# A change to a kernel

A Trainium2 kernel in raw Bass. Each change is traced through the code before it is run; then its result is given, and at the end why.

## The inputs

From the reference program:

~~~python
D_MODEL = 1024
BATCH = 1
SEQ = 256
DEPTH = 1
N_HEADS = 8
QK_NOPE_DIM = 64
QK_ROPE_DIM = 32
V_HEAD_DIM = 64
Q_LORA_RANK = 256
KV_LORA_RANK = 128
ATTN_WIDTH = N_HEADS * V_HEAD_DIM
CONV_WIDTH = 512
CONV_K = 3
N_BRANCH = 2
BRANCH_WIDTH = 512
D_FF = 2816
N_SUB = 3
ROPE_THETA = 10000.0
Q_BLOCK = 128
EPS = 1e-6
IN_COLS = Q_LORA_RANK + KV_LORA_RANK + QK_ROPE_DIM + 3 * CONV_WIDTH + N_BRANCH * D_MODEL
GRID_W = 64
HEAD_DIM_A = 128
N_Q_HEADS_A = 8
N_KV_HEADS_A = 2
HEAD_DIM_B = 64
N_HEADS_PER_DIL = 4
DIL_PAIRS = ((128, 1), (512, 4), (2048, 16))
N_HEADS_B = N_HEADS_PER_DIL * len(DIL_PAIRS)
BAND_BLOCK = 64
N_REL_BUCKETS = 32
REL_MAX_DIST = 1024
D_FF_2 = 4 * D_MODEL
D_PLE = 256
NORM_EPS = 1e-6
NEG_INF = -1e30
SPLIT_SIZES = (
    N_Q_HEADS_A * HEAD_DIM_A,
    N_KV_HEADS_A * HEAD_DIM_A,
    N_KV_HEADS_A * HEAD_DIM_A,
    N_HEADS_B * HEAD_DIM_B,
    N_HEADS_B * HEAD_DIM_B,
    N_HEADS_B * HEAD_DIM_B,
    D_MODEL,
    D_MODEL,
)
def setup_inputs(seed=0):
    out = dict(first_inputs(seed))
    for name, value in second_inputs(seed + 1).items():
        if name != "x":
            out[name + "_2"] = value
    return out
def setup_inputs(seed=0):
    import zlib
    import numpy as np
    out = dict(_drawn_inputs(seed))
    spreads = {}
    factors = {'b_ada': 2.871,
     'q_a_norm': 8.0,
     'kv_a_norm': 8.0,
     'q_norm_nope': 8.0,
     'k_norm_nope': 8.0,
     'q_norm_rope': 8.0,
     'k_norm_rope': 8.0,
     'norm_mix_g_2': 7.644,
     'b_gate_2': 21.684,
     'q_norm_g_2': 8.0,
     'k_norm_g_2': 8.0,
     'norm_ple_g_2': 200.0,
     'norm_mlp_g_2': 5.835,
     'p_2': 3.428,
     'w_ple_gate_2': 4.888,
     'w_ple_2': 3.437}
    for name, (base, spread) in spreads.items():
        noise = np.random.default_rng([zlib.crc32(name.encode()), seed]).standard_normal(out[name].shape)
        drawn = base * np.exp(spread * noise) if base else spread * noise
        out[name] = __import__('jax').numpy.asarray(drawn.astype(out[name].dtype))
    for name, factor in factors.items():
        out[name] = (out[name] * factor).astype(out[name].dtype)
    return out
~~~

## The kernel

This version passes the check below. Parts that the changes do not touch are left out, as marked.

~~~python
from contextlib import ExitStack
import concourse.bass as bass
from concourse import mybir
F32 = mybir.dt.float32
F32R = mybir.dt.float32r
I32 = mybir.dt.int32
ALU = mybir.AluOpType
ACT = mybir.ActivationFunctionType
AX = mybir.AxisListType
P = 128
S = 256
T = S // P
D = 1024
KD = D // P
N = 512
EPS = 1e-6
UNIT = 4 * N
SLOTS = 3
D_FF = 2816
FG = 256
GROUPS = D_FF // FG
D_FF_2 = 4096
GROUPS_2 = D_FF_2 // N
H = 8
NOPE, ROPE = 64, 32
QK = NOPE + ROPE
# ... lines 27 to 30 left out
HA, HKV, DA = 8, 2, 128
HB, DB, NG = 4, 64, 3
A_SCALE = float(DA) ** -0.5
B_SCALE = float(DB) ** -0.5
# ... lines 35 to 37 left out
SPAN = 512
# ... lines 39 to 48 left out
U_C0, U_XV, U_GC, U_GB, U_UQ, U_UKV, U_GATE = 33, 35, 37, 39, 41, 42, 43
U_BRC, U_BRA, U_WO = 51, 53, 55
# ... lines 51 to 58 stand in the diff
COLS = {}
_n = 0
for _name, _w in (("b_ada", ADA), ("norm_w", 3 * KD), ("q_a", 2), ("kv_a", 1), ("conv", 12), ("mix", KD),
# ... lines 62 to 75 left out
RS_SCALE = -8192.0
def build(nc, A, out):
    ctx = ExitStack()
    with ctx:
        def sb(name, shape, dt=F32):
            return ctx.enter_context(nc.sbuf_tensor(name, shape, dt))
        signals = {}
        def sig(name):
            if name not in signals:
                signals[name] = ctx.enter_context(nc.semaphore(name))
            return signals[name]
# ... lines 87 to 93 left out
        ident = sb("ident", [P, P])
# ... lines 95 to 108 left out
        qk_gain = sb("qk_gain", [P, 1])
        arena = sb("arena", [P, 19968])
# ... lines 111 to 124 left out
        hid = shaped(sp.take(T * N), "p (t n) -> p t n", t=T)
# ... lines 126 to 134 left out
        YP = ctx.enter_context(nc.psum_tensor("YP", [P, 4 * N], F32))
        GP = ctx.enter_context(nc.psum_tensor("GP", [P, 2 * N], F32))
        TP = ctx.enter_context(nc.psum_tensor("TP", [P, 2 * N], F32))
        def bank(ps, n):
            return ps[:, n * N:(n + 1) * N]
        def pair(ps, n=0):
            return ps[:, n * N:(n + 2) * N].rearrange("p (t n) -> p t n", t=2)
        def x_bank(phase, k):
# ... lines 143 to 148 stand in the diff
        def part(n):
            return slice(n * N, (n + 1) * N)
        def tok(t):
            return slice(t * P, (t + 1) * P)
# ... lines 153 to 168 left out
        w_hi, w_lo, w_used = sig("unit_hi"), sig("unit_lo"), sig("unit_used")
# ... lines 170 to 172 left out
        def col(name, k=0, n=1):
            a = COLS[name][0] + k
            return cols[:, a:a + n]
# ... lines 176 to 179 left out
        bias_dram = nc.dram_tensor("bias_scratch", [P, HB * NG * SPAN], F32, kind="Internal").ap()
# ... lines 181 to 185 left out
        hidT = two(0, 4)
        cT = two(0, 3)
        oT, ocT = two(0, 4), two(2048, 4)
        obT, mT2 = two(0, 2), two(0, 8)
        pT = two(2048, 2)
        mT = (hT_hi, hT_lo)
# ... lines 192 to 194 left out
        QKN = sp.take(2 * T * H * QK)
        Qn = shaped(QKN[:, 0:T * H * QK], "p (t h d) -> p t h d", t=T, h=H)
        Kn = shaped(QKN[:, T * H * QK:], "p (t h d) -> p t h d", t=T, h=H)
        merged = shaped(QKN[:, 0:T * D], "p (t d) -> p t d", t=T)
        QT = shaped(sp.take(H * S), "p (h s) -> p h s", h=H)
        KT = shaped(sp.take(H * S), "p (h s) -> p h s", h=H)
# ... lines 201 to 206 left out
        oc = shaped(xv.rearrange("p t n -> p (t n)"), "p (k s) -> p k s", k=4)
        gb = shaped(sp.take(T * N), "p (t n) -> p t n", t=T)
        c_late = gb.rearrange("p t n -> p (t n)")
        gates = shaped(sp.take(T * 2 * D), "p (t n) -> p t n", t=T)
        On = shaped(sp.take(T * N), "p (t n) -> p t n", t=T)
        uT = shaped(sp.take(4 * (S + 2)), "p (k s) -> p k s", k=4)
        c_at = sp.at
        c_act = arena[:, c_at:c_at + D]
# ... lines 215 to 217 left out
        gated = shaped(uT.rearrange("p k s -> p (k s)")[:, 0:T * N], "p (t n) -> p t n", t=T)
# ... lines 219 to 344 left out
        def _(pe):
            def passes(out_ap, xT, k, t, slot, at, width, start, stop):
                tok = slice(t * P, (t + 1) * P)
                hi, lo = whi[:, slot, at:at + width], wlo[:, slot, at:at + width]
                nc.tensor.matmul(out_ap, xT[0][:, k, tok], hi, start=start, stop=False)
                nc.tensor.matmul(out_ap, xT[0][:, k, tok], lo, start=False, stop=False)
                return nc.tensor.matmul(out_ap, xT[1][:, k, tok], hi, start=False, stop=stop)
            def project(u, xT, nk, outs, width=N, each=None):
                for k in range(nk):
                    if k % 4 == 0:
                        pe.wait_ge(w_lo, u + k // 4 + 1)
                    if each is not None:
                        pe.wait_ge(sig(each[0]), each[1] + k + 1)
                    for t in range(T):
                        last = passes(outs[t][:, 0:width], xT, k, t, (u + k // 4) % SLOTS, (k % 4) * N, width,
                                      k == 0, k == nk - 1)
                    if k % 4 == 3:
                        last.then_inc(w_used, 1)
# ... lines 363 to 407 left out
            def spread_gate(sub, half, ps):
                pe.wait_ge(sig("diag"), KD * (sub + 1))
                pe.wait_ge(sig("ones_set"), 1)
                for k in range(4):
                    last = nc.tensor.matmul(ps[:, k * P:(k + 1) * P], ones[:, :], diag[:, 4 * half + k, :],
                                            start=True, stop=True)
                last.then_inc(sig("gate_spread"), 1)
# ... lines 415 to 428 left out
            def project_tiles(u, xT, nk, outs, phase=None, at=None):
                for t in range(T):
                    for k in range(nk):
                        if t == 0 and k % 4 == 0:
                            pe.wait_ge(w_lo, u + k // 4 + 1)
                        if t == T - 1 and k == at:
                            turn_tile(phase, 0)
                        last = passes(outs[t], xT, k, t, (u + k // 4) % SLOTS, k % 4 * N, N, k == 0, k == nk - 1)
                        if t == T - 1 and k % 4 == 3:
                            last.then_inc(w_used, 1)
                    if t == 0:
                        last.then_inc(sig("y_part"), 1)
# ... lines 441 to 443 left out
            def swiglu(f, u0):
# ... lines 445 to 523 left out
                pe.wait_ge(hidT_ready, past + GROUPS)
# ... lines 525 to 551 left out
            pe.wait_ge(sig("gate_row"), 2)
# ... lines 553 to 573 left out
            pe.wait_ge(w_lo, U_UQ + 1)
            s = U_UQ % SLOTS
            for t in range(T):
                for k in range(2):
                    passes(bank(YP, 2 + t), cT, k, t, s, k * N, N, k == 0, k == 1)
# ... lines 579 to 584 stand in the diff
            for t in range(T):
                last = passes(bank(YP, t), cT, 2, t, U_UKV % SLOTS, 0, N, True, True)
# ... lines 587 to 590 left out
            for k in range(4):
                for t in range(T):
                    last = nc.tensor.transpose(TP[:, k * S + t * P:k * S + (t + 1) * P],
# ... lines 594 to 606 stand in the diff
                        if m == at:
# ... lines 608 to 613 left out
                    if k % 4 == 0:
                        pe.wait_ge(w_lo, u + 1)
                    for t in range(T):
                        last = passes(bank(YP, t), xT, k, t, u % SLOTS, k % 4 * N, N, k == 0, k == nk - 1)
                    if k % 4 == 3:
# ... lines 619 to 646 stand in the diff
                    pe.wait_ge(sig("pT_copied"), h - 1)
                for j in range(3):
                    c = (h % 2) * N + j * P
                    last = nc.tensor.transpose(TP[:, c:c + P], probs[:, h % 2, j * P:(j + 1) * P],
                                               ident[:, :])
# ... lines 652 to 657 stand in the diff
                    pe.wait_ge(sig("o_set"), h - 1)
                o = YP[:, (2 + h % 2) * N:(2 + h % 2) * N + P]
                pT_ = probsT[:, h % 2]
                v = V[:, :, h * NOPE:(h + 1) * NOPE]
                nc.tensor.matmul(o[:, 0:64], pT_[:, 0:P], v[:, 0], start=True, stop=True)
# ... lines 663 to 702 stand in the diff
            project(U_QA + 2, x_hl, KD, T01)
            project(U_ZB, x_hl, KD, G01)
# ... lines 705 to 707 left out
            def chunk_of(u, k):
                if k % 4 == 0:
                    pe.wait_ge(w_lo, u + k // 4 + 1)
# ... lines 711 to 714 left out
            def more_chunks(a, b):
                for m in range(a, b):
# ... lines 717 to 724 left out
                    else:
                        if m == 8:
                            pe.wait_ge(w_lo, U_ZBH + 1)
# ... lines 728 to 850 left out
            for half in range(2):
# ... lines 852 to 858 left out
                for k in range(4 * half, 4 * half + 4):
                    if k % 4 == 0:
                        pe.wait_ge(w_lo, U_WO2 + half + 1)
                    pe.wait_ge(sig("mT2"), k + 1)
                    for t in range(T):
                        last = passes(bank(GP, t), mT2, k, t, (U_WO2 + half) % SLOTS, k % 4 * N, N,
# ... lines 865 to 871 stand in the diff
                        continue
                    pe.wait_ge(w_lo, v + 1)
                    for j in range(4):
                        k = 4 * half + j
                        for t in range(T):
# ... lines 877 to 891 stand in the diff
            def ff_units(c):
# ... lines 893 to 901 left out
            pe.wait_ge(w_lo, U_PLE + 1)
            for t, n in by_half:
                if n:
                    pe.wait_ge(sig("ple_copied"), t + 1)
                for k in range(2):
                    last = passes(bank(GP, t), pT, k, t, U_PLE % SLOTS, (2 * k + n) * N, N, k == 0, k == 1)
                if (t, n) == by_half[-1]:
# ... lines 909 to 915 stand in the diff
            project_tiles(U_PGATE + 2, x_hl, KD, [bank(YP, 2), bank(YP, 3)])
        @block.scalar
        def _(act):
            def hi(q, slot):
# ... lines 920 to 923 left out
                nc.scalar.activation(whi[:, slot, :], raw[:, slot, :], ACT.Copy).then_inc(w_hi, 1)
            def his(a, b):
                for v in range(a, b):
                    hi(v // SLOTS, v % SLOTS)
# ... lines 928 to 931 left out
            def left(phase, t):
                act.wait_ge(sig("x_rs"), T * phase + t + 1)
                nc.scalar.activation(xn[:, t, part(0)], x[:, t, part(0)], ACT.Identity, scale=xs[:, 3, t:t + 1])\
                    .then_inc(sig(f"x_left{t}"), 1)
# ... lines 936 to 939 left out
            def shifted(phase, t, ks):
                act.wait_ge(sig("mod_ready"), phase)
                for k in ks:
                    act.wait_ge(sig(f"turned{t}"), turned(phase, t, k))
                    nc.scalar.activation(hy[:, k, tok(t)], x_bank(phase, k)[:, tok(t)], ACT.Identity,
                                         bias=mod[:, 24 * phase + k:24 * phase + k + 1], scale=modA[:, k:k + 1])\
                        .then_inc(sig(f"hy_ready{t}"), 1)
                    if k in ACT_HI[t]:
                        act.wait_ge(sig(f"hy_ready{t}"), ready(phase, t, k))
                        nc.scalar.activation(hT_hi[:, k, tok(t)], hy[:, k, tok(t)], ACT.Copy)\
                            .then_inc(sig(f"h_hi{t}"), 1)
            def gained(phase, t, gain, ks=range(KD)):
                for k in ks:
                    act.wait_ge(sig(f"turned{t}"), turned(phase, t, k))
                    nc.scalar.activation(hT_hi[:, k, tok(t)], x_bank(phase, k)[:, tok(t)], ACT.Identity,
                                         scale=col(gain, k)).then_inc(sig(f"h_hi{t}"), 1)
# ... lines 956 to 961 left out
            def gate_copy(sub, half, ps):
                act.wait_ge(sig("gate_spread"), 2 * sub + half + 1)
                nc.scalar.activation(gate_b[:, half * N:(half + 1) * N], ps[:, 0:N], ACT.Copy)\
                    .then_inc(sig("gate_row"), 1)
            def copy(dst, src, name):
                nc.scalar.activation(dst, src, ACT.Copy).then_inc(sig(name), 1)
# ... lines 968 to 1105 left out
            for k in range(3):
                nc.scalar.activation(cT[0][:, k, :], TP[:, k * S:(k + 1) * S], ACT.Identity,
                                     scale=col("q_a", k) if k < 2 else col("kv_a"))\
                    .then_inc(sig("cT_hi"), 1)
# ... lines 1110 to 1125 stand in the diff
            nc.scalar.activation(sqk[:, :, :, :], Kn[:, :, :, 0:NOPE], ACT.Square).then_inc(sig("sq_qk"), 1)
            act.wait_ge(w_used, U_UKV + 1)
            copy(V[:, :, :], pair(YP), "v_in")
            his(45, 47)
            act.wait_ge(w_used, U_GATE + 2)
            act.wait_ge(sig("bias_row_stored"), 16)
# ... lines 1132 to 1154 stand in the diff
                act.wait_ge(sig("m_ready"), h + 1)
                nc.scalar.activation(probs[:, h % 2, 0:P], probs[:, h % 2, 0:P], ACT.Exp,
                                     bias=nm[:, 2 * (h % 2):2 * (h % 2) + 1], scale=MLA_SCALE,
                                     accum_out=den[:, 2 * (h % 2):2 * (h % 2) + 1])
                nc.scalar.activation(probs[:, h % 2, P:384], probs[:, h % 2, P:384], ACT.Exp,
# ... lines 1160 to 1172 stand in the diff
                copy(probsT[:, h % 2, :], bank(TP, h % 2)[:, 0:384], "pT_copied")
# ... lines 1174 to 1202 stand in the diff
            gained(3, 1, "mix", range(4))
# ... lines 1204 to 1228 left out
            def a_copy(r):
                act.wait_ge(sig("a_turned"), r + 1)
                if r < 5:
                    dst = KaT[:, :, :] if r == 4 else QaT[:, 2 * r:2 * r + 2, :]
                else:
                    dst = (QbT if r < 8 else KbT)[:, 2 * ((r - 5) % 3):2 * ((r - 5) % 3) + 2, :]
                nc.scalar.activation(dst, bank(TP, r % 2).rearrange("p (h s) -> p h s", h=2), ACT.Copy,
                                     scale=B_SCALE if 5 <= r < 8 else 1.0).then_inc(sig("aT_copied"), 1)
# ... lines 1237 to 1314 left out
            act.dma_start(gain_row[:, :], A["final_g"].partition_broadcast(P)).then_inc(sig("last_loaded"), 16)
# ... lines 1316 to 1326 stand in the diff
                unit_at(v + 3, m)
# ... lines 1328 to 1357 left out
            for i, (t, n) in enumerate(by_half):
# ... lines 1359 to 1362 left out
                nc.scalar.activation(psig[:, t, n * N:(n + 1) * N], bank(YP, 2 * n + t), ACT.Sigmoid,
                                     scale=xs[:, 3, t:t + 1]).then_inc(sig("pgate"), 1)
# ... lines 1365 to 1368 left out
        def _(dve):
            steps = [0]
            def link(ins):
                steps[0] += 1
                ins.then_inc(sig("dve_step"), 1)
                dve.wait_ge(sig("dve_step"), steps[0])
            def step(ins):
                steps[0] += 1
                ins.then_inc(sig("dve_step"), 1)
# ... lines 1378 to 1383 left out
            def los(a, b):
                for v in range(a, b):
                    lo(v // SLOTS, v % SLOTS)
# ... lines 1387 to 1437 left out
            def right(phase, t, both=False):
                if both:
                    nc.vector.tensor_scalar(xn[:, t, part(0)], x[:, t, part(0)], xs[:, 3, t:t + 1], None, ALU.mult)\
                        .then_inc(sig(f"x_left{t}"), 1)
                nc.vector.tensor_scalar(xn[:, t, part(1)], x[:, t, part(1)], xs[:, 3, t:t + 1], None, ALU.mult)\
                    .then_inc(sig(f"x_right{t}"), 1)
# ... lines 1444 to 1455 left out
            def split(phase, t, ks):
                for k in ks:
                    hi_, lo_ = hT_hi[:, k, tok(t)], hT_lo[:, k, tok(t)]
                    if k in ACT_HI[t]:
                        dve.wait_ge(sig(f"h_hi{t}"), hi_count(phase, t, k))
                    else:
                        dve.wait_ge(sig(f"hy_ready{t}"), ready(phase, t, k))
                        link(nc.vector.tensor_copy(hi_, hy[:, k, tok(t)]))
                    nc.vector.tensor_tensor(lo_, hy[:, k, tok(t)], hi_.bitcast(F32), ALU.subtract)\
                        .then_inc(sig(f"h{t}"), 1)
# ... lines 1466 to 1471 left out
            def scaled_lo(name, ready, base, ps, dst, n, gain, first=0):
                for k in range(first, n):
                    dve.wait_ge(sig(ready), base + k - k % 2 + 2)
                    src = ps[:, k * S:(k + 1) * S]
                    if gain is None:
                        ins = nc.vector.tensor_tensor(dst[1][:, k, :], src, dst[0][:, k, :].bitcast(F32), ALU.subtract)
                    else:
                        ins = nc.vector.scalar_tensor_tensor(dst[1][:, k, :], src, col(gain, k),
                                                             dst[0][:, k, :].bitcast(F32), ALU.mult, ALU.subtract)
                    ins.then_inc(sig(name), 1)
# ... lines 1482 to 1639 left out
            def ada_some(a, b):
                for n in range(a, b):
                    r = n - ADA_RING3
                    ada_block(r % RING, (ADA_RING3 - ADA_FIRST) // RING4 + r // RING, mod[:, n:n + 1])
# ... lines 1644 to 1657 left out
            def first_lo_piece(i):
# ... lines 1659 to 1664 left out
                nc.vector.tensor_tensor(wlo[:, 0, c], raw[:, 0, c], whi[:, 0, c].bitcast(F32), ALU.subtract)\
                    .then_inc(sig("first_wlo") if i < FIRST - 1 else w_lo, 1)
# ... lines 1667 to 1695 left out
            for j, (a, w) in enumerate(parts):
                for t in range(T):
                    ins = nc.vector.tensor_tensor_reduce(
# ... lines 1699 to 1714 left out
            for k in range(3):
                gain = col("q_a", k) if k < 2 else col("kv_a")
# ... lines 1717 to 1722 stand in the diff
            link(nc.vector.tensor_tensor(krot[:, 0], kr, tables[:, 1, 0], ALU.mult))
            link(nc.vector.tensor_tensor(krot[:, 1, :, 0:16], kr[:, :, 16:32], tables[:, 1, 1, :, 0:16], ALU.mult))
            link(nc.vector.tensor_tensor(krot[:, 1, :, 16:32], kr[:, :, 0:16], tables[:, 1, 1, :, 16:32], ALU.mult))
# ... lines 1726 to 1737 stand in the diff
            los(44, 45)
            dve.wait_ge(sig("sq_qk"), 2)
            for t in range(T):
                step(nc.vector.tensor_reduce(st[:, t * H:(t + 1) * H], sqq[:, t, :, 0:NOPE], AX.X, ALU.add))
                step(nc.vector.tensor_reduce(st[:, 16 + t * H:16 + (t + 1) * H], sqk[:, t, :, :], AX.X, ALU.add))
                step(nc.vector.tensor_reduce(st[:, 32 + t * H:32 + (t + 1) * H], sqq[:, t, :, NOPE:QK], AX.X, ALU.add))
            los(45, 46)
            settle()
# ... lines 1746 to 1752 stand in the diff
            nc.vector.tensor_tensor(Kn[:, :, :, 0:NOPE], Kn[:, :, :, 0:NOPE], per_head(16, NOPE), ALU.mult)\
                .then_inc(sig("qk_ready"), 1)
            qr = Qn[:, :, :, NOPE:QK]
            link(nc.vector.tensor_tensor(qr, qr, per_head(32, ROPE), ALU.mult))
            def over_heads(u_, a, b):
                return tables[:, 0, u_, :, a:b].unsqueeze(2).to_broadcast([P, T, H, b - a])
            link(nc.vector.tensor_tensor(ropa[:, :, :, :], qr, over_heads(0, 0, ROPE), ALU.mult))
# ... lines 1760 to 1774 stand in the diff
                nc.vector.tensor_tensor(oc[:, k, :], oc[:, k, :], TP[:, k * S:(k + 1) * S], ALU.mult)\
                    .then_inc(sig("oc"), 1)
            los(48, 50)
            for k in range(4):
# ... lines 1779 to 1785 stand in the diff
                    dve.wait_ge(sig("causal_loaded"), 16)
# ... lines 1787 to 1796 left out
            def heads_out(h):
# ... lines 1798 to 1800 left out
                for t in range(T):
                    a = (2 + h % 2) * N + t * 64
                    ins = nc.vector.tensor_scalar(On[:, t, h * 64:(h + 1) * 64], YP[:, a:a + 64],
                                                  rden[:, c + t:c + t + 1], None, ALU.mult)
                ins.then_inc(sig("o_set"), 1)
            def branch_c(n):
                dve.wait_ge(w_used, U_BRC + n + 1)
                dve.wait_ge(sig("gate_set"), 3 + n)
                nc.vector.tensor_tensor(merged[:, :, n * N:(n + 1) * N], pair(YP),
# ... lines 1810 to 1861 stand in the diff
                    lo_piece(61, k // 2)
# ... lines 1863 to 1879 left out
            for w, name in ((1, "ka"), (0, "qa")):
                g = row(name)
                for t in range(T):
# ... lines 1883 to 1886 left out
                    ins = nc.vector.tensor_tensor(tabs_a[:, 2 * w, t, :], g[:, :], cosx[:, t, :], ALU.mult)
# ... lines 1888 to 1890 left out
            def rotate(z, heads, w):
                z = z.rearrange("p t (h d) -> p t h d", h=heads)
                other = swapped[:, 0:T * heads * DA].rearrange("p (t h d) -> p t h d", t=T, h=heads)
                for t in range(T):
                    for half in range(4):
                        a, o = 32 * half, 32 * (half ^ 1)
                        tb = tabs_a[:, 2 * w + 1, t, a:a + 32].unsqueeze(1).to_broadcast([P, heads, 32])
                        ins = nc.vector.tensor_tensor(other[:, t, :, a:a + 32], z[:, t, :, o:o + 32], tb, ALU.mult)
# ... lines 1899 to 1902 left out
                nc.vector.tensor_tensor(z, z, other, ALU.add).then_inc(sig("rot_a"), 1)
# ... lines 1904 to 2005 left out
            nc.vector.tensor_tensor(obT[1][:, :, :], YP[:, 0:2 * S].rearrange("p (k s) -> p k s", k=2),
                                    obT[0][:, :, :].bitcast(F32), ALU.subtract).then_inc(sig("obT"), 1)
# ... lines 2008 to 2018 left out
            for n in range(2):
# ... lines 2020 to 2024 left out
                nc.vector.tensor_tensor(merged2[:, :, n * N:(n + 1) * N], merged2[:, :, n * N:(n + 1) * N],
                                        gated2[:, :, :], ALU.add).then_inc(sig("merged2"), 1)
# ... lines 2027 to 2039 left out
            los(U_FF + 2, U_FF + 3)
# ... lines 2041 to 2053 stand in the diff
                unit_at(v + 3, m)
                square(c)
# ... lines 2056 to 2225 left out
~~~

## The check

Each version is built for the chip and then run in the instruction-level simulator with its race detector on. The run must end, and the outputs must be finite and agree with the reference within bounds. A version can fail by a data race, a semaphore race, a deadlock, NaN or inf, wrong values, a read of memory that it has not written, or a refusal by the build. The simulator fills memory that was never written with NaN and refuses most reads of bytes that still belong to an earlier tile. The race detector takes semaphore waits and drains, with what follows from them, as order. Queue order serves between TensorE's matmuls and transposes, except in the row-tile case below; on another engine it does not order a compute instruction's write after an earlier compute instruction's read, whatever the distance. It also counts as data races, when nothing orders them, two engines on one PSUM bank and 32-partition quadrant, reads included; two matmuls from different row tiles of one tiling mode into one bank and quadrant; and two Pool instructions in which different Q7 cores both read or both write the same 16 partitions, the cores being counted from each operand's start partition. A wait on an engine's compute instruction covers its earlier compute instructions. Most reads of SBUF or PSUM bytes last written under another tensor's name are refused, padding included.

## Change 1, to the kernel above

~~~diff
--- before.py
+++ after.py
@@ -51,8 +51,8 @@
 U_KVA, U_QA, U_ZB, U_ZBH, U_GATE2 = 92, 94, 98, 106, 107
 U_WOB, U_WOA, U_WO2, U_FF, U_PLE, U_PGATE = 115, 116, 120, 124, 154, 157
 UNITS = 161
-BEFORE = ((8, 8), (10, 11), (12, 13), (14, 16), (16, 17), (18, 20), (20, 21), (22, 23))
-WITHIN = ((8, 10), (11, 12), (13, 14), (16, 16), (17, 18), (20, 20), (21, 22), (23, 24))
+BEFORE = ((8, 10), (11, 12), (13, 14), (15, 16), (17, 18), (20, 20), (21, 21), (22, 22))
+WITHIN = ((10, 11), (12, 13), (14, 15), (16, 17), (18, 20), (20, 21), (21, 22), (22, 23))
 BEFORE_A = ((4, 6), (7, 7), (8, 8), (10, 11), (12, 12), (14, 15), (16, 17), (18, 19))
 WITHIN_A = ((6, 7), (7, 8), (8, 10), (11, 12), (12, 14), (15, 16), (17, 18), (19, 20))
 WITHIN_B = ((20, 23), (23, 26), (26, 28), (28, 32), (32, 34), (34, 36), (36, 40), (40, 44))
@@ -143,6 +143,8 @@
             if phase % 2:
                 return (GP, TP)[k // 4][:, k % 4 * S:(k % 4 + 1) * S]
             return YP[:, k * S:(k + 1) * S]
+        def o_bank(k):
+            return (bank(TP, 0), bank(TP, 0), bank(TP, 1), bank(YP, 2))[k][:, k % 2 * S:(k % 2 + 1) * S]
         b_units = {0: 111, 1: 112, 2: 113, 4: 114, 5: 115, 6: 116}
         by_tile = [(0, 0), (0, 1), (1, 0), (1, 1)]
         by_half = [(0, 0), (1, 0), (0, 1), (1, 1)]
@@ -579,6 +581,8 @@
                 for k in range(2):
                     passes(TP[:, t * 256:(t + 1) * 256], cT, k, t, s, 2 * N + k * 256, 256, k == 0, k == 1)
                 last = passes(bank(GP, t), cT, 2, t, s, 3 * N, N, True, True)
+                if t == 0:
+                    last.then_inc(sig("uq_tile"), 1)
             last.then_inc(w_used, 1)
             pe.wait_ge(sig("gb_copied"), 1)
             pe.wait_ge(w_lo, U_UKV + 1)
@@ -594,13 +598,20 @@
                                                xv[:, t, k * P:(k + 1) * P], ident[:, :])
             last.then_inc(sig("u_turned"), 1)
             pe.wait_ge(sig("k_in"), 2)
-            project(U_GATE + 2, x_hl, KD, G01)
-            pe.wait_ge(sig("uT_copied"), 1)
-            for k in range(4):
-                for t in range(T):
-                    last = nc.tensor.transpose(TP[:, k * S + t * P:k * S + (t + 1) * P],
-                                               gb[:, t, k * P:(k + 1) * P], ident[:, :])
-            last.then_inc(sig("gb_turned"), 1)
+            for half in range(2):
+                pe.wait_ge(w_lo, U_GATE + 3 + half)
+                if half:
+                    pe.wait_ge(sig("uT_copied"), 1)
+                    for k in range(4):
+                        for t in range(T):
+                            last = nc.tensor.transpose(TP[:, k * S + t * P:k * S + (t + 1) * P],
+                                                       gb[:, t, k * P:(k + 1) * P], ident[:, :])
+                    last.then_inc(sig("gb_turned"), 1)
+                for k in range(4 * half, 4 * half + 4):
+                    for t in range(T):
+                        last = passes(bank(GP, t), x_hl, k, t, (U_GATE + 2 + half) % SLOTS, k % 4 * N, N,
+                                      k == 0, k == KD - 1)
+                last.then_inc(w_used, 1)
             def some_chunks(a, b, waits):
                 for m in range(a, b):
                     for at, name, value in waits:
@@ -619,28 +630,28 @@
                         last.then_inc(w_used, 1)
             fill_waits = ((0, "v_in", 1), (8, "gate_set", 3), (16, "gate_raw", 1), (16, "ocT", 4), (20, "brc", 1))
             some_chunks(0, 4, fill_waits)
-            pe.wait_ge(sig("oc"), 4)
+            pe.wait_ge(sig("oc"), 5)
             pe.wait_ge(sig("qk_ready"), 2)
-            for r in range(H):
-                src, h0 = (Qn, 2 * r) if r < 4 else (Kn, 2 * (r - 4))
+            def heads_turn(r):
                 if r >= 2:
                     pe.wait_ge(sig("qkT_copied"), r - 1)
                 for j in range(2):
                     for t in range(T):
                         c = (r % 2) * N + j * S + t * P
-                        last = nc.tensor.transpose(TP[0:QK, c:c + P], src[:, t, h0 + j, :], ident[:, :])
+                        last = nc.tensor.transpose(TP[0:QK, c:c + P], (Qn, Kn)[r % 2][:, t, r - r % 2 + j, :], ident[:, :])
                 last.then_inc(sig("qk_turned"), 1)
-                if r % 2 == 0:
-                    some_chunks(4 + r // 2, 5 + r // 2, fill_waits)
-            pe.wait_ge(sig("qkT_copied"), H)
-            pe.wait_ge(sig("gate_set"), 2)
             def scores(h):
+                pe.wait_ge(sig("qkT_copied"), h - h % 2 + 2)
                 if h >= 2:
                     pe.wait_ge(sig("m_ready"), h - 1)
                 ps = bank(GP, h % 2)
                 nc.tensor.matmul(ps[:, 0:P], QT[0:QK, h, 0:P], KT[0:QK, h, 0:P], start=True, stop=True)
                 nc.tensor.matmul(ps[:, P:P + S], QT[0:QK, h, P:S], KT[0:QK, h, :], start=True, stop=True)\
                     .then_inc(sig("s_ready"), 1)
+            def heads_back(k):
+                for t in range(T):
+                    last = nc.tensor.transpose(o_bank(k)[:, tok(t)], On[:, t, k * P:(k + 1) * P], ident[:, :])
+                return last
             def mix(h):
                 pe.wait_ge(sig("p_ready"), h + 1)
                 if h >= 2:
@@ -652,6 +663,11 @@
                 last.then_inc(sig("p_turned"), 1)
                 if h + 2 < H:
                     scores(h + 2)
+                if h == H - 1:
+                    pe.wait_ge(sig("pT_copied"), H - 1)
+                    pe.wait_ge(sig("o_set"), 4)
+                    heads_back(0)
+                    heads_back(1).then_inc(sig("o_turned"), 1)
                 some_chunks(*WITHIN[h], fill_waits)
                 pe.wait_ge(sig("pT_copied"), h + 1)
                 if h >= 2:
@@ -663,40 +679,55 @@
                 nc.tensor.matmul(o[:, 64:P], pT_[:, P:2 * P], v[:, 0], start=True, stop=False)
                 nc.tensor.matmul(o[:, 64:P], pT_[:, 2 * P:3 * P], v[:, 1], start=False, stop=True)\
                     .then_inc(sig("o_ready"), 1)
+            heads_turn(0)
+            heads_turn(1)
+            some_chunks(4, 5, fill_waits)
+            heads_turn(2)
+            heads_turn(3)
+            some_chunks(5, 6, fill_waits)
+            pe.wait_ge(sig("gate_set"), 2)
             scores(0)
             scores(1)
+            heads_turn(4)
+            heads_turn(5)
+            some_chunks(6, 7, fill_waits)
+            heads_turn(6)
+            heads_turn(7)
+            some_chunks(7, 8, fill_waits)
+            pe.wait_ge(sig("qkT_copied"), H)
             for h in range(H):
                 some_chunks(*BEFORE[h], fill_waits)
                 mix(h)
+            heads_back(2).then_inc(sig("o_turned"), 1)
+            some_chunks(23, 24, fill_waits)
             pe.wait_ge(sig("o_set"), H)
-            for k in range(4):
-                for t in range(T):
-                    last = nc.tensor.transpose(TP[:, k * S + t * P:k * S + (t + 1) * P],
-                                               On[:, t, k * P:(k + 1) * P], ident[:, :])
-            last.then_inc(sig("o_turned"), 1)
+            heads_back(3).then_inc(sig("o_turned"), 1)
             project(U_BRA, oT, 4, G01, N, ("oT", 0))
             project(U_BRA + 1, oT, 4, T01)
-            for half in range(2):
-                spread_gate(1, half, bank(YP, 2 + half))
-            pe.wait_ge(sig("brc"), 2)
-            for half in range(2):
+            def merged_turn(half):
                 pe.wait_ge(sig("merged"), half + 1)
-                if half:
-                    pe.wait_ge(sig("gate_row"), 4)
                 for k in range(4 * half, 4 * half + 4):
                     for t in range(T):
                         last = nc.tensor.transpose(YP[:, k * S + t * P:k * S + (t + 1) * P],
                                                    merged[:, t, k * P:(k + 1) * P], ident[:, :])
                     if k % 2:
                         last.then_inc(sig("m_turned"), 1)
-                for k in range(4 * half, 4 * half + 4):
-                    if k % 4 == 0:
-                        pe.wait_ge(w_lo, U_WO + half + 1)
-                    pe.wait_ge(sig("mT"), k + 1)
-                    for t in range(T):
-                        last = passes(bank(GP, t), x_hl, k, t, (U_WO + half) % SLOTS, k % 4 * N, N, k == 0, k == KD - 1)
-                last.then_inc(w_used, 1)
-            project_tiles(U_WO + 2, x_hl, KD, T01, 2, 6)
+            pe.wait_ge(sig("brc"), 2)
+            merged_turn(0)
+            for half in range(2):
+                spread_gate(1, half, bank(YP, 2 + half))
+            for k in range(KD):
+                if k % 4 == 0:
+                    pe.wait_ge(w_lo, U_WO + k // 4 + 1)
+                if k == 3:
+                    pe.wait_ge(sig("gate_row"), 4)
+                    merged_turn(1)
+                pe.wait_ge(sig("mT"), k + 1)
+                for t in range(T):
+                    last = passes(bank(GP, t), x_hl, k, t, (U_WO + k // 4) % SLOTS, k % 4 * N, N, k == 0, k == KD - 1)
+                if k % 4 == 3:
+                    last.then_inc(w_used, 1)
+            project_tiles(U_WO + 2, x_hl, KD, T01, 2, 7)
             swiglu(1, U_FFN[1])
             project_by_unit(3, U_KVA, Y01)
             project(U_QA, x_hl, KD, Y23)
@@ -865,7 +896,7 @@
                                       k == 0, k == KD - 1)
                 last.then_inc(w_used, 1)
             project_tiles(U_WO2 + 2, mT2, KD, T01, 4, 4)
-            hid_ready, hidT_ready = sig("hid_ff"), sig("hidT_ff")
+            hid_ready, hidT_ready, past = sig("hid"), sig("hidT"), 2 * GROUPS
             def ff_up(c, units, halves_=(0, 1)):
                 for half, (v, slot) in enumerate(units):
                     if half not in halves_:
@@ -877,15 +908,15 @@
                             last = passes(bank(GP, t), x_hl, k, t, slot, j * N, N, k == 0, k == KD - 1)
                     last.then_inc(w_used, 1)
             def ff_turn(c):
-                pe.wait_ge(hid_ready, c + 1)
+                pe.wait_ge(hid_ready, c + (past + 1))
                 for k in range(4):
                     for t in range(T):
                         last = nc.tensor.transpose(TP[:, k * S + t * P:k * S + (t + 1) * P],
                                                    hid[:, t, k * P:(k + 1) * P], ident[:, :])
-                last.then_inc(sig("ff_turned"), 1)
+                last.then_inc(sig("hid_turned"), 1)
             def ff_group(c, units, start, halves_=(0, 1)):
                 ff_up(c, units[0:2], halves_)
-                pe.wait_ge(hidT_ready, c)
+                pe.wait_ge(hidT_ready, c + past)
                 for j in range(2):
                     rows_unit(units[2 + j][0], units[2 + j][1], hidT, 2 * j, 2, start and j == 0, False)
                 ff_turn(c)
@@ -909,7 +940,7 @@
                     last.then_inc(w_used, 1)
                 else:
                     last.then_inc(sig("ple"), 1)
-            pe.wait_ge(hidT_ready, GROUPS_2)
+            pe.wait_ge(hidT_ready, past + GROUPS_2)
             pe.wait_ge(sig("ple_copied"), 4)
             last_rows([U_PLE + 1, U_PLE + 2], hidT, 5)
             project_first(5, U_PGATE, [bank(YP, 0), bank(YP, 1)], (0, 4))
@@ -1110,16 +1141,18 @@
             his(40, 44)
             act.wait_ge(w_used, U_GB + 2)
             copy(gb[:, :, :], pair(YP), "gb_copied")
-            his(44, 45)
-            act.wait_ge(w_used, U_UQ + 1)
             for t in range(T):
+                if t == 0:
+                    act.wait_ge(sig("uq_tile"), 1)
+                else:
+                    act.wait_ge(w_used, U_UQ + 1)
                 nc.scalar.activation(Qn[:, t, :, 0:NOPE], bank(YP, 2 + t).rearrange("p (h d) -> p h d", h=H), ACT.Copy)\
                     .then_inc(sig("q_in"), 1)
+                nc.scalar.activation(Kn[:, t, :, 0:NOPE], bank(GP, t).rearrange("p (h d) -> p h d", h=H),
+                                     ACT.Copy).then_inc(sig("k_in"), 1)
             nc.scalar.activation(Qn[:, :, :, NOPE:QK], TP[:, 0:2 * 256].rearrange("p (t h d) -> p t h d", t=T, h=H),
                                  ACT.Copy).then_inc(sig("q_in"), 1)
-            for t in range(T):
-                nc.scalar.activation(Kn[:, t, :, 0:NOPE], bank(GP, t).rearrange("p (h d) -> p h d", h=H),
-                                     ACT.Copy).then_inc(sig("k_in"), 1)
+            his(44, 45)
             act.wait_ge(sig("q_in"), 3)
             act.wait_ge(sig("k_in"), 2)
             nc.scalar.activation(sqq[:, :, :, :], Qn[:, :, :, :], ACT.Square).then_inc(sig("sq_qk"), 1)
@@ -1132,23 +1165,32 @@
             nc.scalar.activation(gates[:, :, 0:N], pair(YP, 2), ACT.Sigmoid).then_inc(sig("gate_set"), 1)
             act.wait_ge(sig("u_turned"), 1)
             copy(uT[:, :, 2:2 + S], TP[:, :].rearrange("p (k s) -> p k s", k=4), "uT_copied")
-            his(47, 50)
+            his(47, 48)
+            act.wait_ge(sig("qk_ready"), 1)
+            for k in range(4):
+                ins = nc.scalar.activation(oc[:, k, :], uT[:, k, 2:2 + S], ACT.Identity, scale=col("conv", 8 + k))
+            ins.then_inc(sig("oc"), 1)
+            his(48, 49)
+            act.wait_ge(sig("gb_turned"), 1)
+            copy(c_late, c_act[:, :], "c_act")
             act.wait_ge(w_used, U_GATE + 4)
             nc.scalar.activation(gates[:, :, N:2 * N], pair(GP), ACT.Sigmoid).then_inc(sig("gate_set"), 1)
-            act.wait_ge(sig("gb_turned"), 1)
-            copy(c_late, c_act[:, :], "c_act")
+            his(49, 50)
             for k in range(4):
-                act.wait_ge(sig("oc"), k + 1)
+                act.wait_ge(sig("oc"), k + 2)
                 copy(ocT[0][:, k, :], oc[:, k, :], "ocT_hi")
             act.wait_ge(sig("qk_gain"), 1)
-            for r in range(H):
+            def heads_copy(r):
                 act.wait_ge(sig("qk_turned"), r + 1)
-                dst = (QT if r < 4 else KT)[0:QK, 2 * (r % 4):2 * (r % 4) + 2, :]
+                dst = (QT, KT)[r % 2][0:QK, r - r % 2:r - r % 2 + 2, :]
                 src = TP[0:QK, (r % 2) * N:(r % 2) * N + N].rearrange("p (h s) -> p h s", h=2)
-                nc.scalar.activation(dst, src, ACT.Identity, scale=qk_gain[0:QK, :] if r < 4 else 1.0)\
+                nc.scalar.activation(dst, src, ACT.Identity, scale=1.0 if r % 2 else qk_gain[0:QK, :])\
                     .then_inc(sig("qkT_copied"), 1)
-                if r == 4:
-                    his(50, 51)
+            heads_copy(0)
+            heads_copy(1)
+            his(50, 51)
+            for r in range(2, H):
+                heads_copy(r)
             act.wait_ge(w_used, U_GATE + 6)
             nc.scalar.activation(gates[:, :, 2 * N:3 * N], pair(YP), ACT.Sigmoid).then_inc(sig("gate_set"), 1)
             def exps(h):
@@ -1160,13 +1202,14 @@
                                      bias=nm[:, 2 * (h % 2) + 1:2 * (h % 2) + 2], scale=MLA_SCALE,
                                      accum_out=den[:, 2 * (h % 2) + 1:2 * (h % 2) + 2]).then_inc(sig("p_ready"), 1)
             exps(0)
+            exps(1)
             his(51, 52)
             for h in range(H):
+                if 1 <= h < H - 1:
+                    exps(h + 1)
                 if h == 3:
                     act.wait_ge(w_used, U_GATE + 8)
                     copy(gates[:, :, 3 * N:4 * N], pair(YP), "gate_raw")
-                if h + 1 < H:
-                    exps(h + 1)
                 act.wait_ge(sig("p_turned"), h + 1)
                 if h >= 2:
                     act.wait_ge(sig("o_ready"), h - 1)
@@ -1174,29 +1217,34 @@
                 if h in (1, 3, 5):
                     his(52 + h // 2, 53 + h // 2)
             act.wait_ge(sig("o_turned"), 1)
-            for k in (0, 2):
-                copy(oT[0][:, k:k + 2, :], bank(TP, k // 2).rearrange("p (k s) -> p k s", k=2), "oT_hi")
+            nc.scalar.activation(oT[0][:, 0:2, :], bank(TP, 0).rearrange("p (k s) -> p k s", k=2), ACT.Copy)\
+                .then_inc(sig("oT_hi"), 1)
+            for k in (2, 3):
+                act.wait_ge(sig("o_turned"), k)
+                copy(oT[0][:, k, :], o_bank(k), "oT_hi")
             act.wait_ge(sig("gate_raw"), 1)
             nc.scalar.activation(gates[:, :, 3 * N:4 * N], gates[:, :, 3 * N:4 * N], ACT.Sigmoid)\
                 .then_inc(sig("gate_set"), 1)
             his(55, 56)
-            his(56, 58)
+            his(56, 57)
+            def merged_hi(a, b):
+                for k in range(a, b):
+                    act.wait_ge(sig("m_turned"), k // 2 + 1)
+                    copy(mT[0][:, k, :], YP[:, k * S:(k + 1) * S], "mT_hi")
+            merged_hi(0, 4)
             for half in range(2):
                 gate_copy(1, half, bank(YP, 2 + half))
-            for k in range(KD):
-                act.wait_ge(sig("m_turned"), k // 2 + 1)
-                copy(mT[0][:, k, :], YP[:, k * S:(k + 1) * S], "mT_hi")
-            his(58, 59)
-            his(59, 60)
+            his(57, 58)
+            merged_hi(4, KD)
+            his(58, 60)
             for t in range(T):
                 square(2, t, 0)
             square(2, 0, 1)
             his(60, 61)
-            shifted(2, 0, range(6))
+            shifted(2, 0, range(3))
             square(2, 1, 1)
-            shifted(2, 0, range(6, KD))
+            shifted(2, 0, range(3, KD))
             his(61, 62)
-            left(2, 1)
             shifted(2, 1, range(KD))
             swiglu(1, U_FFN[1])
             gained(3, 0, "mix")
@@ -1316,11 +1364,11 @@
             def relu(c, v):
                 act.wait_ge(w_used, v)
                 if not isinstance(c, int) or c >= 1:
-                    act.wait_ge(sig("hid_ff"), c)
+                    act.wait_ge(sig("hid"), c + 2 * GROUPS)
                 scaled_tiles(ACT.Relu, silu, group_out(c), "relu")
             def ff_hi(c):
-                act.wait_ge(sig("ff_turned"), c + 1)
-                copy(hidT[0][:, :, :], TP[:, :].rearrange("p (k s) -> p k s", k=4), "hidT_hi_ff")
+                act.wait_ge(sig("hid_turned"), c + (2 * GROUPS + 1))
+                copy(hidT[0][:, :, :], TP[:, :].rearrange("p (k s) -> p k s", k=4), "hidT_hi")
             def unit_at(v, m=0):
                 hi(m * 4 + v // SLOTS, v % SLOTS)
             def ff_group(c, v, m=0):
@@ -1717,6 +1765,7 @@
                 nc.vector.scalar_tensor_tensor(cT[1][:, k, :], TP[:, k * S:(k + 1) * S], gain,
                                                cT[0][:, k, :].bitcast(F32), ALU.mult, ALU.subtract)\
                     .then_inc(sig("cT"), 1)
+            los(40, 41)
             dve.wait_ge(sig("krope"), 2)
             dve.wait_ge(sig("tables"), 8)
             kr = cqkv[:, :, Q_LORA + KV_LORA:C0]
@@ -1726,12 +1775,12 @@
             link(nc.vector.tensor_tensor(krot[:, 0], krot[:, 0], krot[:, 1], ALU.add))
             link(nc.vector.tensor_copy(Kn[:, :, :, NOPE:QK],
                                        krot[:, 0].unsqueeze(2).to_broadcast([P, T, H, ROPE])))
-            los(40, 42)
             dve.wait_ge(w_used, U_GC + 2)
             dve.wait_ge(sig("xv_copied"), 1)
             nc.vector.tensor_tensor(xv[:, :, :], xv[:, :, :], pair(GP), ALU.mult).then_inc(sig("u_set"), 1)
+            los(41, 43)
             ada_some(52, 54)
-            los(42, 44)
+            los(43, 44)
             ada_some(54, 56)
             nc.vector.tensor_tensor(qk_gain[0:NOPE, :], col("gq")[0:NOPE, :], col("gk")[0:NOPE, :], ALU.mult)
             nc.vector.memset(qk_gain[NOPE:QK, :], 1.0).then_inc(sig("qk_gain"), 1)
@@ -1746,7 +1795,7 @@
             mean(0, 32, NOPE)
             mean(32, 16, ROPE)
             rsqrt(48)
-            los(46, 48)
+            los(46, 47)
             def per_head(a, w):
                 return rs[:, a:a + 16].rearrange("p (t h) -> p t h", t=T).unsqueeze(3).to_broadcast([P, T, H, w])
             nc.vector.tensor_tensor(Qn[:, :, :, 0:NOPE], Qn[:, :, :, 0:NOPE], per_head(0, NOPE), ALU.mult)
@@ -1760,15 +1809,12 @@
             link(nc.vector.tensor_tensor(ropb[:, :, :, 0:16], qr[:, :, :, 16:32], over_heads(1, 0, 16), ALU.mult))
             link(nc.vector.tensor_tensor(ropb[:, :, :, 16:32], qr[:, :, :, 0:16], over_heads(1, 16, 32), ALU.mult))
             nc.vector.tensor_tensor(qr, ropa[:, :, :, :], ropb[:, :, :, :], ALU.add).then_inc(sig("qk_ready"), 1)
-            dve.wait_ge(sig("uT_copied"), 1)
-            for j in (2, 1, 0):
+            los(47, 48)
+            dve.wait_ge(sig("oc"), 1)
+            for j in (1, 0):
                 for k in range(4):
-                    tap = col("conv", 4 * j + k)
-                    if j == 2:
-                        ins = nc.vector.tensor_scalar(oc[:, k, :], uT[:, k, j:j + S], tap, None, ALU.mult)
-                    else:
-                        ins = nc.vector.scalar_tensor_tensor(oc[:, k, :], uT[:, k, j:j + S], tap, oc[:, k, :],
-                                                             ALU.mult, ALU.add)
+                    ins = nc.vector.scalar_tensor_tensor(oc[:, k, :], uT[:, k, j:j + S], col("conv", 4 * j + k),
+                                                         oc[:, k, :], ALU.mult, ALU.add)
                 link(ins)
             dve.wait_ge(sig("gb_turned"), 1)
             for k in range(4):
@@ -1779,7 +1825,6 @@
                 dve.wait_ge(sig("ocT_hi"), k + 1)
                 nc.vector.tensor_tensor(ocT[1][:, k, :], oc[:, k, :], ocT[0][:, k, :].bitcast(F32), ALU.subtract)\
                     .then_inc(sig("ocT"), 1)
-            los(50, 51)
             def masked_max(h):
                 dve.wait_ge(sig("s_ready"), h + 1)
                 if h == 0:
@@ -1810,52 +1855,69 @@
                                         gates[:, :, D + n * N:D + (n + 1) * N], ALU.mult).then_inc(sig("brc"), 1)
             dve.wait_ge(sig("c_act"), 2)
             silu_c[0] = c_late
+            ada_some(56, 57)
             masked_max(0)
             masked_max(1)
-            los(51, 52)
+            ada_some(57, 58)
+            los(50, 51)
+            ada_some(58, 60)
             for h in range(H):
-                if h == 5:
+                if h == 4:
                     branch_c(0)
                 heads_out(h)
                 if h + 2 < H:
                     masked_max(h + 2)
+                if h == 0:
+                    los(51, 52)
                 if h in (1, 3, 5):
                     los(52 + h // 2, 53 + h // 2)
-                if h < 4:
-                    ada_some(56 + 2 * h, 58 + 2 * h)
-            for k in (0, 2):
-                dve.wait_ge(sig("oT_hi"), k // 2 + 1)
-                nc.vector.tensor_tensor(oT[1][:, k:k + 2, :], bank(TP, k // 2).rearrange("p (k s) -> p k s", k=2),
-                                        oT[0][:, k:k + 2, :].bitcast(F32), ALU.subtract).then_inc(sig("oT"), 2)
+                if h == 2:
+                    ada_some(60, 61)
+                if h == 6:
+                    dve.wait_ge(sig("oT_hi"), 1)
+                    nc.vector.tensor_tensor(oT[1][:, 0:2, :], bank(TP, 0).rearrange("p (k s) -> p k s", k=2),
+                                            oT[0][:, 0:2, :].bitcast(F32), ALU.subtract).then_inc(sig("oT"), 2)
+            for k in (2, 3):
+                dve.wait_ge(sig("oT_hi"), k)
+                nc.vector.tensor_tensor(oT[1][:, k, :], o_bank(k), oT[0][:, k, :].bitcast(F32), ALU.subtract)\
+                    .then_inc(sig("oT"), 1)
             branch_c(1)
+            ada_some(61, 62)
             diagonals(1, 1.0)
+            def merge(n):
+                dve.wait_ge(w_used, U_BRA + n + 1)
+                link(nc.vector.tensor_tensor(gated[:, :, :], pair((GP, TP)[n]), gates[:, :, n * N:(n + 1) * N],
+                                             ALU.mult))
+            def merged_add(n):
+                nc.vector.tensor_tensor(merged[:, :, n * N:(n + 1) * N], merged[:, :, n * N:(n + 1) * N],
+                                        gated[:, :, :], ALU.add).then_inc(sig("merged"), 1)
             los(55, 56)
             dve.wait_ge(sig("brc"), 2)
-            for n in range(2):
-                los(56 + n, 57 + n)
-                dve.wait_ge(w_used, U_BRA + n + 1)
-                if n:
-                    dve.wait_ge(sig("merged"), 1)
-                link(nc.vector.tensor_tensor(gated[:, :, :], pair((GP, TP)[n]), gates[:, :, n * N:(n + 1) * N],
-                                             ALU.mult))
-                nc.vector.tensor_tensor(merged[:, :, n * N:(n + 1) * N], merged[:, :, n * N:(n + 1) * N],
-                                        gated[:, :, :], ALU.add).then_inc(sig("merged"), 1)
-                if n == 0:
-                    scaled_lo("mT", "mT_hi", 0, YP, mT, 4, None)
+            merge(0)
+            merged_add(0)
+            los(56, 57)
+            dve.wait_ge(sig("merged"), 1)
+            merge(1)
+            scaled_lo("mT", "mT_hi", 0, YP, mT, 4, None)
+            merged_add(1)
+            ada_some(62, 64)
             scaled_lo("mT", "mT_hi", 0, YP, mT, KD, None, 4)
-            los(58, 60)
+            los(57, 59)
             dve.wait_ge(ada_done, ADA - KD)
             modulate(2, 2)
-            for t, n in by_half[:3]:
-                residual(2, t, n, U_WO + 4, gtbank, 1)
+            residual(2, 0, 0, U_WO + 4, gtbank, 1)
+            residual(2, 1, 0, U_WO + 4, gtbank, 1)
+            los(59, 60)
+            residual(2, 0, 1, U_WO + 4, gtbank, 1)
             norm_factor(2, 0)
             right(2, 0, True)
             los(60, 61)
-            split(2, 0, range(4))
+            split(2, 0, range(1))
             residual(2, 1, 1, U_WO + 4, gtbank, 1)
-            split(2, 0, range(4, KD))
+            split(2, 0, range(1, 6))
             norm_factor(2, 1)
-            right(2, 1)
+            right(2, 1, True)
+            split(2, 0, range(6, KD))
             for k in range(KD):
                 split(2, 1, [k])
                 if k % 2:
@@ -2041,13 +2103,13 @@
             def square(c):
                 dve.wait_ge(sig("relu"), c + 1)
                 if not isinstance(c, int) or c >= 1:
-                    dve.wait_ge(sig("ff_turned"), c)
+                    dve.wait_ge(sig("hid_turned"), c + 2 * GROUPS)
                 nc.vector.tensor_tensor(hid[:, :, :], silu[:, :, :], silu[:, :, :], ALU.mult)\
-                    .then_inc(sig("hid_ff"), 1)
+                    .then_inc(sig("hid"), 1)
             def ff_lo(c):
-                dve.wait_ge(sig("hidT_hi_ff"), c + 1)
+                dve.wait_ge(sig("hidT_hi"), c + (2 * GROUPS + 1))
                 nc.vector.tensor_tensor(hidT[1][:, :, :], TP[:, :].rearrange("p (k s) -> p k s", k=4),
-                                        hidT[0][:, :, :].bitcast(F32), ALU.subtract).then_inc(sig("hidT_ff"), 1)
+                                        hidT[0][:, :, :].bitcast(F32), ALU.subtract).then_inc(sig("hidT"), 1)
             def unit_at(v, m=0):
                 lo(m * 4 + v // SLOTS, v % SLOTS)
             def ff_group(c, v, m=0):
~~~

### Trace

1. Hunks in order.
- `BEFORE`/`WITHIN`: new chunk ranges.
- `o_bank(k)`: k=0,1 in TP bank 0, k=2 in TP bank 1, k=3 in the upper half of YP bank 2.
- Q up-projection: new semaphore `uq_tile`. The gate project is split by halves, with the `gb` transposes between.
- PE heads: `oc` wait 4→5, `heads_turn(r)` interleaving Q and K, `scores` waits `qkT_copied`, `heads_back` in three pieces.
- PE merge: `merged_turn(0)` before the gate spread, `merged_turn(1)` at k==3.
- FF: `hid_ff`, `hidT_ff`, `ff_turned` folded into `hid`, `hidT`, `hid_turned` with base `2 * GROUPS`.
- ACT: per-tile Q/K copies. The first convolution tap moves here (reads `uT`, writes `oc`). `his`, `exps`, `oT` and merged are reordered, and `left(2,1)` is removed.
- DVE: `los`/`ada_some` moved, taps 1 and 0 only, `uT_copied` wait removed, oT split, merge split, `right(2,1,True)`.

2. Chunk ranges: 8–10, 10–11, 11–12, 12–13, 13–14, 14–15, 15–16, 16–17, 17–18, 18–20, (20,20), 20–21, 21–22, 22–23, then `some_chunks(23, 24, ...)`. With 0–4 and 4..8 outside, every m from 0 to 23 is met once. Unit is 47+m//4, so U_BRC=51 is m 16..19, which agrees with `U_GATE + 8` = 51 for the raw gate.

3. Can the weight ring stall? `his(52,53)` at ACT h=1 reuses unit 49's slot. Its last chunk, 11, is in BEFORE[1], ahead of the `p_turned` that ACT awaits. `his(53,54)` at h=3 needs m=15, in BEFORE[3]; `his(54,55)` at h=5 needs m=19, in WITHIN[4]. At m=16 PE waits `gate_raw`. ACT at h=3 first runs `exps(4)`, which needs `masked_max(4)` at DVE h=2, hence `o_ready` 3 from mix(2). That is already past. m=20 needs `brc` 1: branch_c(0) at DVE h=4 waits `w_used` 52, given in WITHIN[4], before mix(5). No cycle.

4. `heads_back(0)` and `(1)` at h=7 write TP bank 0, last holding h=6's probabilities; `pe.wait_ge(sig("pT_copied"), H - 1)` = 7 frees it. They read heads 0..3 of `On`, covered by `o_set` 4. `heads_back(2)` writes TP bank 1 after mix(7) waited `pT_copied` 8, and reads heads 4,5 under `o_set` 6. `heads_back(3)` writes YP bank 2 after `o_set` 8, which ends heads_out(6)'s read. DVE at h=6 waits `oT_hi` 1; that needs mix(7), whose `m_ready` 8 came at DVE h=5. Closed.

5. Per-tile copies: after `uq_tile`, ACT reads YP bank 2 and GP bank 0 while PE writes YP bank 3, TP bank 0's second half and GP bank 1. The banks are disjoint, and TP is read after `w_used` 42. Closed.

6. `oc` now has two incrementing engines. ACT adds 1; DVE's four adds follow `dve.wait_ge(sig("oc"), 1)`. So value 1 can only be ACT's, and ACT's waits `k + 2` and PE's 5 count correctly. No semaphore race.

7. The moved tap. ACT writes `copy(uT[:, :, 2:2 + S], ..., "uT_copied")`, then `his(47, 48)`, then `act.wait_ge(sig("qk_ready"), 1)`, then `nc.scalar.activation(oc[:, k, :], uT[:, k, 2:2 + S], ...)`. All four reads touch bytes the same engine just wrote. Is there a wait that covers the write's completion? `uT_copied` itself is not awaited by ACT. The Trainium skill's VectorE page says a same-engine read after a write needs a semaphore there; for ScalarE the skill's PSUM page gives strict FIFO, which does not make the read wait for the write's completion. Between two compute instructions of one engine, with no wait or drain that covers the earlier one, the check grants queue order only to TensorE's matmuls and transposes, except in the row-tile case. The printed code follows that: before squaring its own `Qn` ACT waits `q_in` 3, before sigmoid on its own raw gate it waits `gate_raw` 1, and before copying its own `hy` it waits `hy_ready`.

8. Does `qk_ready` 1 imply the uT copy indirectly? It is DVE's increment on the Kn multiply. Before it DVE waits `sq_qk` 2 and runs `los(45, 46)`, `los(46, 47)`, whose ACT halves are `his(45, 47)`. On ACT all of these precede the uT copy. The first ACT signal after the copy is `his(47, 48)`, consumed by `los(47, 48)`, which DVE places after `qk_ready` 2. So `qk_ready` 1 can rise with the copy unfinished. The bodies of `mean` and `rsqrt` are left out, but ACT's printed stream between `sq_qk` and the copy offers them no ACT signal that covers the copy.

9. Can `his(47, 48)` supply the order? The body of `hi` is partly left out. Unit 47 takes slot 2 from unit 44, freed by `w_used` 45, which ACT already awaited before the copy; the slot's raw reload follows unit 44's splits. Neither comes after `uT_copied`. PE's own `uT_copied` wait leads to `gb_turned`, which ACT awaits only after the tap, and after `his(48, 49)`. Nothing orders the pair.

10. DVE's removed `uT_copied` wait is covered for its own reads: `oc` 1 follows the ACT copy in ACT's queue, and a wait covers earlier instructions. ACT overwriting `oc` (the bytes of `xv`) is ordered after PE's transposes by `u_turned`. Only the ACT pair stays open.

11. Merge section: merged_turn(0) writes YP banks 0 and 1 after `brc` 2. The spreads use YP 2, 3 after `oT` 4 and `o_set` 8. merged_turn(1) rewrites YP 2, 3 after `gate_row` 4. `gated` is rewritten after `merged` 1. DVE gives `merged` 2 after mT 0..3, which PE does not gate on k==3. No cycle. `left(2, 1)` is replaced by `right(2, 1, True)`, so `x_left1` keeps its count.

12. FF names: with eleven groups in each of two swiglu calls, `2 * GROUPS` = 22 fits the existing `past + GROUPS` wait. The swiglu increments are left out, so this rests on that line.

13. Weighing: no deadlock, count fault or bank conflict appears in the printed lines. The read of `uT` on ACT after ACT's own write has no covering wait on any schedule, so a race report on `uT` is expected at the first tap. The residual doubt is whether the detector accepts a write followed by a read on ScalarE; the kernel's habit of self-waits speaks against that.

Verdict before the run: it fails with a data race (chance of passing: 17 in 100).

### Result

The version failed with a data race.

~~~text
RaceCondition: Single-core race (core 0)
READ(arena) without proper synchronization with prior op WRITE(arena) which is Activation instruction #167, but this READ is only synchronized with Activation instructions through #165.
Prior Instruction I-4410 : ACT Activation wait:S[u_turned]>=1 out=[dt.float32@arena_set+16194:[[19968, 128], [258, 4], [1, 256]]] in=[dt.float32@TP_set:[[1024, 128], [1, 1024]], 0, 1, 0] func=ActivationFunctionType.Copy  update:S[uT_copied]++1
Current Instruction I-4415 : ACT Activation wait:S[qk_ready]>=1 out=[dt.float32@arena_set+9024:[[19968, 128], [1, 256]]] in=[dt.float32@arena_set+16194:[[19968, 128], [1, 256]], 0, dt.float32@cols_set+107:[[137, 128], [1, 1]], 0] func=ActivationFunctionType.Identity 
~~~

## Trying a fix

Steps 7 to 9 found this: I-4415 is the first tap, I-4410 the `uT_copied` copy, Activation instruction #167; `qk_ready` reaches only #165. ACT must await `uT_copied` before the tap. Placed there, one wait covers all four taps, and `his(47, 48)` still precedes it.

~~~diff
--- before.py
+++ after.py
@@ -1167,4 +1167,5 @@
             copy(uT[:, :, 2:2 + S], TP[:, :].rearrange("p (k s) -> p k s", k=4), "uT_copied")
             his(47, 48)
+            act.wait_ge(sig("uT_copied"), 1)
             act.wait_ge(sig("qk_ready"), 1)
             for k in range(4):
~~~

The copy's own increment brings `uT_copied` to 1, so waiting for it orders the write before all four tap reads. The copy needs only `u_turned`, which precedes the wait, so no cycle forms, and no count changes. The remaining risk is a second fault that this one hid, in the reordered merge, the normalisation after it or the folded `hid` counts, where left-out bodies matter. The printed waits there appear consistent, so passing is more likely than not. Chance of passing: 79 in 100.

The patched version passed the check.

The pass confirms that waiting for `uT_copied` orders the copy before all four taps; the patched version was not run on a chip. The patch cures the fault and gives up no part of the change. "needs only `u_turned`" leaves out earlier waits in ACT's queue, such as `act.wait_ge(w_used, U_GATE + 2)`; they too stand before the new wait, so no cycle follows. The printed code shows no second place to mend.

## Why change 1 failed

The deciding rule is the check's own: queue order serves between TensorE's matmuls and transposes, except in the row-tile case, and does not order ACT's read after ACT's write. Before the change DVE read `uT` for this tap, after `dve.wait_ge(sig("uT_copied"), 1)`, so the wait named the very write.

Harm on a chip is not run. The Trainium skill's VectorE page reports stale same-engine reads without a semaphore, a ScalarE case included, but also that one intervening VectorE op removes them. A conversion intervenes here, so it stays open.

The trace in hindsight. The forecast before the run was right, and for the reported cause. Steps 7 and 8 decided it, and they hold. The result settles the doubt left in step 13, whether the detector accepts this write followed by a read on ScalarE: it does not. The patched version's pass settles, for the checker, the places closed in steps 2 to 6 and 10 to 12. Steps 8, 9 and 12 leaned partly on left-out lines (`mean` and `rsqrt`, the body of `hi`, the swiglu increments).

To carry over. When an operation moves to the engine that produced its input, replace the old cross-engine wait with a wait or a drain that covers that engine's own producing write, unless one already does. For any other semaphore standing in for it, check which of the engine's instructions that semaphore actually covers.
